# Serialize the Pool zero fills and give the first-layer row normalization its own semaphores

A Trainium2 kernel in raw Bass, reviewed for correctness before it was run.

## The reference

~~~python
import jax, jax.numpy as jnp
from jax import lax
import numpy as np
D_MODEL = 1024
BATCH = 1
SEQ = 256
DEPTH = 2
N_A_LAYERS = DEPTH // 2
N_B_LAYERS = DEPTH - N_A_LAYERS
RMS_EPS = 1e-6
RWKV_HEAD = 64
RWKV_HEADS = D_MODEL // RWKV_HEAD
LORA_DECAY = 64
LORA_AAA = 64
LORA_MV = 32
LORA_GATE = 160
LNX_EPS = 64e-5
ATT_HEAD = 64
HEADS_PER_GROUP = D_MODEL // ATT_HEAD
DILATED_GROUPS = ((128, 1), (512, 4), (2048, 16))
N_GROUPS = len(DILATED_GROUPS)
BLOCK = 128
ROPE_THETA = 10000.0
Q_WIDTH = N_GROUPS * HEADS_PER_GROUP * ATT_HEAD
O_WIDTH = HEADS_PER_GROUP * ATT_HEAD
D_FF = -(-8 * D_MODEL // (3 * 256)) * 256
kernel_name = "yoco_rwkv7_dilated_window_hybrid"
def rms_norm(x, g):
    x32 = x.astype(jnp.float32)
    y = x32 * lax.rsqrt(jnp.mean(x32 * x32, axis=-1, keepdims=True) + RMS_EPS)
    return (y * g.astype(jnp.float32)).astype(x.dtype)
def rope_tables(seq):
    inv = ROPE_THETA ** (-jnp.arange(0, ATT_HEAD, 2, dtype=jnp.float32) / ATT_HEAD)
    ang = jnp.arange(seq, dtype=jnp.float32)[:, None] * inv[None, :]
    return jnp.cos(ang), jnp.sin(ang)
def apply_rope(t, cos, sin):
    c = cos[None, :, None, None, :]
    s = sin[None, :, None, None, :]
    t32 = t.astype(jnp.float32)
    t1, t2 = jnp.split(t32, 2, axis=-1)
    return jnp.concatenate([t1 * c - t2 * s, t2 * c + t1 * s], axis=-1).astype(t.dtype)
def swiglu_ffn(x, norm_g, w_gu, w_down):
    h = rms_norm(x, norm_g)
    gate, up = jnp.split(h @ w_gu, 2, axis=-1)
    return (jax.nn.silu(gate) * up) @ w_down
def wkv7_scan(r, w, k, v, a, b):
    Bn, Sn, Hn, Nn = r.shape
    def step(state, inp):
        r_t, w_t, k_t, v_t, a_t, b_t = inp
        sa = jnp.einsum('bhij,bhj->bhi', state, a_t)
        state = (state * w_t[:, :, None, :] + sa[..., None] * b_t[:, :, None, :]
                 + v_t[..., None] * k_t[:, :, None, :])
        return state, jnp.einsum('bhij,bhj->bhi', state, r_t)
    xs = tuple(jnp.moveaxis(t, 1, 0) for t in (r, w, k, v, a, b))
    state0 = jnp.zeros((Bn, Hn, Nn, Nn), jnp.float32)
    _, out = lax.scan(step, state0, xs)
    return jnp.moveaxis(out, 0, 1)
def rwkv7_time_mix(x, v_first, norm_g, mu, w_r, w_k, w_v, w0, w1, w2, a0, a1, a2,
                   g1, g2, k_k, k_a, r_k, lnx_g, lnx_b, w_o, v_mix):
    Bn, Sn, Dn = x.shape
    f32 = jnp.float32
    h = rms_norm(x, norm_g)
    dx = jnp.pad(h, ((0, 0), (1, 0), (0, 0)))[:, :-1] - h
    xr, xw, xk, xv, xa, xg = (h + dx * mu[i] for i in range(6))
    r = xr @ w_r
    w = -jax.nn.softplus(-(w0 + jnp.tanh(xw @ w1) @ w2)) - 0.5
    k = xk @ w_k
    v = xv @ w_v
    if v_mix is None:
        v_first = v
    else:
        v0, v1, v2 = v_mix
        v = v + (v_first - v) * jax.nn.sigmoid(v0 + (xv @ v1) @ v2)
    a = jax.nn.sigmoid(a0 + (xa @ a1) @ a2)
    g = jax.nn.sigmoid(xg @ g1) @ g2
    heads = lambda t: t.astype(f32).reshape(Bn, Sn, RWKV_HEADS, RWKV_HEAD)
    kk = heads(k * k_k)
    kk = kk / jnp.maximum(jnp.sqrt(jnp.sum(kk * kk, axis=-1, keepdims=True)), 1e-12)
    k = k * (1.0 + (a - 1.0) * k_a)
    rh, kh, vh, ah = heads(r), heads(k), heads(v), heads(a)
    decay = jnp.exp(-jnp.exp(heads(w)))
    o = wkv7_scan(rh, decay, kh, vh, -kk, kk * ah)
    mean = jnp.mean(o, axis=-1, keepdims=True)
    var = jnp.mean(jnp.square(o - mean), axis=-1, keepdims=True)
    o = (o - mean) * lax.rsqrt(var + LNX_EPS)
    o = o.reshape(Bn, Sn, Dn) * lnx_g.astype(f32) + lnx_b.astype(f32)
    bonus = jnp.sum(rh * kh * r_k.astype(f32), axis=-1, keepdims=True) * vh
    y = (o + bonus.reshape(Bn, Sn, Dn)) * g.astype(f32)
    return y.astype(x.dtype) @ w_o, v_first
def dilated_window_attention(q, k, v, window, dilation):
    Bn, Sn, Hn, Dh = q.shape
    span = window // dilation
    L = Sn // dilation
    nblk = -(-L // BLOCK)
    Lp = nblk * BLOCK
    def to_blocks(t):
        t = t.reshape(Bn, L, dilation, Hn, Dh).transpose(0, 2, 1, 3, 4)
        t = jnp.pad(t, ((0, 0), (0, 0), (0, Lp - L), (0, 0), (0, 0)))
        return t.reshape(Bn, dilation, nblk, BLOCK, Hn, Dh)
    def with_prev(t):
        prev = jnp.pad(t, ((0, 0), (0, 0), (1, 0), (0, 0), (0, 0), (0, 0)))[:, :, :-1]
        return jnp.concatenate([prev, t], axis=3)
    qb = to_blocks(q)
    kc = with_prev(to_blocks(k))
    vc = with_prev(to_blocks(v))
    s = jnp.einsum('brnqhd,brnkhd->brnhqk', qb, kc,
                   preferred_element_type=jnp.float32) * (Dh ** -0.5)
    qi = jnp.arange(BLOCK)[:, None]
    kj = jnp.arange(2 * BLOCK)[None, :]
    dist = qi + BLOCK - kj
    nb = jnp.arange(nblk)[:, None, None]
    valid = (dist >= 0) & (dist <= span) & ((nb > 0) | (kj >= BLOCK))
    s = jnp.where(valid[None, None, :, None, :, :], s, -jnp.inf)
    m = jnp.max(s, axis=-1, keepdims=True)
    p = jnp.exp(s - m)
    den = jnp.sum(p, axis=-1, keepdims=True)
    o = jnp.einsum('brnhqk,brnkhd->brnqhd', p, vc.astype(jnp.float32))
    o = o / jnp.swapaxes(den, 3, 4)
    lse = jnp.swapaxes((m + jnp.log(den))[..., 0], 3, 4)
    o = o.reshape(Bn, dilation, Lp, Hn, Dh)[:, :, :L].transpose(0, 2, 1, 3, 4).reshape(Bn, Sn, Hn, Dh)
    lse = lse.reshape(Bn, dilation, Lp, Hn)[:, :, :L].transpose(0, 2, 1, 3).reshape(Bn, Sn, Hn)
    return o, lse
def shared_kv(x, kv_norm_g, w_kv, k_norm_g, cos, sin):
    Bn, Sn, _ = x.shape
    h = rms_norm(x, kv_norm_g)
    kv = (h @ w_kv).reshape(Bn, Sn, 2, N_GROUPS, HEADS_PER_GROUP, ATT_HEAD)
    k = apply_rope(rms_norm(kv[:, :, 0], k_norm_g[:, None, :]), cos, sin)
    return k, kv[:, :, 1]
def dilated_mixer(x, k_sh, v_sh, cos, sin, norm_g, w_q, q_norm_g, w_o):
    Bn, Sn, _ = x.shape
    h = rms_norm(x, norm_g)
    q = (h @ w_q).reshape(Bn, Sn, N_GROUPS, HEADS_PER_GROUP, ATT_HEAD)
    q = apply_rope(rms_norm(q, q_norm_g[:, None, :]), cos, sin)
    outs, lses = [], []
    for gi, (window, dilation) in enumerate(DILATED_GROUPS):
        o, l = dilated_window_attention(q[:, :, gi], k_sh[:, :, gi], v_sh[:, :, gi], window, dilation)
        outs.append(o)
        lses.append(l)
    alpha = jax.nn.softmax(jnp.stack(lses), axis=0)
    o = jnp.einsum('gbsh,gbshd->bshd', alpha, jnp.stack(outs))
    return o.reshape(Bn, Sn, O_WIDTH).astype(x.dtype) @ w_o
def setup_inputs(seed: int = 0) -> dict:
    key = jax.random.key(seed)
    ks = iter(jax.random.split(key, 64))
    D, NA, NB = D_MODEL, N_A_LAYERS, N_B_LAYERS
    nrm = lambda shape, scale: jax.random.normal(next(ks), shape, jnp.float32) * scale
    gain = lambda shape: 1.0 + nrm(shape, 0.02)
    return {
        "x": nrm((BATCH, SEQ, D), 1.0),
        "a_norm_g": gain((NA, D)),
        "a_mu": jax.random.uniform(next(ks), (NA, 6, D), jnp.float32),
        "a_w_r": nrm((NA, D, D), D ** -0.5),
        "a_w_k": nrm((NA, D, D), D ** -0.5),
        "a_w_v": nrm((NA, D, D), D ** -0.5),
        "a_w0": jax.random.uniform(next(ks), (NA, D), jnp.float32, -6.5, -1.5),
        "a_w1": nrm((NA, D, LORA_DECAY), D ** -0.5),
        "a_w2": nrm((NA, LORA_DECAY, D), 0.1 * LORA_DECAY ** -0.5),
        "a_a0": nrm((NA, D), 0.1),
        "a_a1": nrm((NA, D, LORA_AAA), D ** -0.5),
        "a_a2": nrm((NA, LORA_AAA, D), 0.5 * LORA_AAA ** -0.5),
        "a_v0": nrm((NA - 1, D), 0.1),
        "a_v1": nrm((NA - 1, D, LORA_MV), D ** -0.5),
        "a_v2": nrm((NA - 1, LORA_MV, D), 0.5 * LORA_MV ** -0.5),
        "a_g1": nrm((NA, D, LORA_GATE), D ** -0.5),
        "a_g2": nrm((NA, LORA_GATE, D), LORA_GATE ** -0.5),
        "a_k_k": 0.85 + nrm((NA, D), 0.05),
        "a_k_a": 1.0 + nrm((NA, D), 0.05),
        "a_r_k": -0.04 + nrm((NA, RWKV_HEADS, RWKV_HEAD), 0.02),
        "a_lnx_g": gain((NA, D)),
        "a_lnx_b": nrm((NA, D), 0.01),
        "a_w_o": nrm((NA, D, D), D ** -0.5),
        "kv_norm_g": gain((D,)),
        "w_kv": nrm((D, 2 * Q_WIDTH), D ** -0.5),
        "k_norm_g": gain((N_GROUPS, ATT_HEAD)),
        "b_norm_g": gain((NB, D)),
        "b_w_q": nrm((NB, D, Q_WIDTH), D ** -0.5),
        "b_q_norm_g": gain((NB, N_GROUPS, ATT_HEAD)),
        "b_w_o": nrm((NB, O_WIDTH, D), O_WIDTH ** -0.5),
        "f_norm_g": gain((DEPTH, D)),
        "f_w_gu": nrm((DEPTH, D, 2 * D_FF), D ** -0.5),
        "f_w_down": nrm((DEPTH, D_FF, D), D_FF ** -0.5),
    }
def reference(x, a_norm_g, a_mu, a_w_r, a_w_k, a_w_v, a_w0, a_w1, a_w2, a_a0, a_a1, a_a2,
              a_v0, a_v1, a_v2, a_g1, a_g2, a_k_k, a_k_a, a_r_k, a_lnx_g, a_lnx_b, a_w_o,
              kv_norm_g, w_kv, k_norm_g, b_norm_g, b_w_q, b_q_norm_g, b_w_o,
              f_norm_g, f_w_gu, f_w_down):
    cos, sin = rope_tables(x.shape[1])
    v_first = None
    k_sh = v_sh = None
    for layer in range(DEPTH):
        if layer < N_A_LAYERS:
            i = layer
            v_mix = None if i == 0 else (a_v0[i - 1], a_v1[i - 1], a_v2[i - 1])
            y, v_first = rwkv7_time_mix(
                x, v_first, a_norm_g[i], a_mu[i], a_w_r[i], a_w_k[i], a_w_v[i],
                a_w0[i], a_w1[i], a_w2[i], a_a0[i], a_a1[i], a_a2[i], a_g1[i], a_g2[i],
                a_k_k[i], a_k_a[i], a_r_k[i], a_lnx_g[i], a_lnx_b[i], a_w_o[i], v_mix)
            x = x + y
        else:
            j = layer - N_A_LAYERS
            x = x + dilated_mixer(x, k_sh, v_sh, cos, sin, b_norm_g[j], b_w_q[j],
                                  b_q_norm_g[j], b_w_o[j])
        x = x + swiglu_ffn(x, f_norm_g[layer], f_w_gu[layer], f_w_down[layer])
        if layer == N_A_LAYERS - 1:
            k_sh, v_sh = shared_kv(x, kv_norm_g, w_kv, k_norm_g, cos, sin)
    return x
_drawn_inputs = setup_inputs
def setup_inputs(seed=0):
    import zlib
    import numpy as np
    out = dict(_drawn_inputs(seed))
    spreads = {}
    factors = {'a_w1': 8.0,
     'a_w2': 8.0,
     'a_lnx_g': 5.291,
     'a_lnx_b': 8.0,
     'kv_norm_g': 8.0,
     'k_norm_g': 8.0,
     'b_norm_g': 8.0,
     'b_q_norm_g': 8.0,
     'f_norm_g': 2.877}
    for name, (base, spread) in spreads.items():
        noise = np.random.default_rng([zlib.crc32(name.encode()), seed]).standard_normal(out[name].shape)
        drawn = base * np.exp(spread * noise) if base else spread * noise
        out[name] = __import__('jax').numpy.asarray(drawn.astype(out[name].dtype))
    for name, factor in factors.items():
        out[name] = (out[name] * factor).astype(out[name].dtype)
    return out
~~~

## The kernel before

This version failed with a data race:

~~~text
RaceCondition: Serialization hazard (Pool instruction with Q7 core 4 writing SBUF partitions 64-79 then Pool instruction with Q7 core 0 writing SBUF partitions 64-79): the earlier instruction is Pool instruction #8 and engine Pool is only synchronized with Pool instructions through #7 when the current instruction issues; two Q7 cores both reading, or both writing, the same 16 SBUF partitions at the same time can corrupt data and hang the Pool engine (seen on trn2 hardware). Make the Pool engine wait for the earlier instruction's completion before it issues the current one.
Earlier instruction:
I-5508 :  PL Memset wait:S[dve_mix]>=3 out=[dt.float32@work_set:[[28000, 128], [1, 4096]]] mode=Const constant=0  update:S[pool_zeros]++1
Current instruction:
I-5510 :  PL Memset wait:S[pe_lora]>=3 out=[dt.float32@work_set+1803264:[[28000, 64], [128, 8], [1, 64]]] mode=Const constant=0  update:S[pool_zeros]++1
~~~

Parts that the change does not touch are left out, as marked.

~~~python
import math
import numpy as np
import concourse.bass as bass
from concourse import mybir
from contextlib import ExitStack
F32 = mybir.dt.float32
I32 = mybir.dt.int32
F32R = mybir.dt.float32r
ALU = mybir.AluOpType
ACT = mybir.ActivationFunctionType
AX = mybir.AxisListType
P = 128
D, T = 1024, 256
KT, RT = D // P, T // P
HD = 64
LW, LG = 64, 160
FF = -(-8 * D // (3 * 256)) * 256
NF = FF // P
GROUPS = ((128, 1), (512, 4), (2048, 16))
NG = len(GROUPS)
KAPPA = math.exp(-0.5)
RMS_EPS, LNX_EPS = 1e-6, 64e-5
LEVELS = 7
NEG = -1e30
SCALE = HD ** -0.5
ROWS = ["mu0", "mu1", "mu2", "mu3", "mu4", "mu5", "w0", "a0", "k_k", "k_a", "r_k", "lnx_g", "lnx_b", "norm_g"]
NR = len(ROWS)
# ... lines 28 to 57 left out
CONSTS = constants()
CAT = {}
# ... lines 60 to 63 left out
NCONST = _at
def program(nc, ins, out):
    ctx = ExitStack()
    with ctx:
        def sb(name, shape, dt=F32):
            return ctx.enter_context(nc.sbuf_tensor(name, shape, dt))
        def sem(name):
            return ctx.enter_context(nc.semaphore(name))
# ... lines 72 to 79 left out
        mhalf = sb("mhalf", [P, 16])
        small = sb("small", [P, 64])
        ring = sb("ring", [P, 6144])
        wmix = sb("wmix", [P, 4, KT * 256])
        WORK = 28000
# ... lines 85 to 91 left out
        work = first.enter_context(nc.sbuf_tensor("work", [P, WORK], F32))
# ... lines 93 to 104 left out
        bank = [ctx.enter_context(nc.psum_tensor(f"bank{i}", [P, 512], F32)) for i in range(3)]
        wide = ctx.enter_context(nc.psum_tensor("wide", [P, 1024], F32))
        bank += [wide[:, 0:512], wide[:, 512:1024]]
        bank += [ctx.enter_context(nc.psum_tensor(f"bank{i}", [P, 512], F32)) for i in range(5, 8)]
# ... lines 109 to 117 left out
        M = work[:, 0:8 * 512].rearrange("p (u m t) -> p u m t", u=8, m=4)
# ... lines 119 to 123 left out
        xs = [cv.take(KT * T, "p (k t) -> p k t", k=KT) for _ in range(3)]
        hn = cv.take(RT * D, "p (r d) -> p r d", r=RT)
        w1s = cv.take(KT * LW, "p (k n) -> p k n", k=KT)
        a1s = cv.take(KT * LW, "p (k n) -> p k n", k=KT)
# ... lines 128 to 167 left out
        BLK = (slice(0, HD), slice(HD, P))
        NGRP = D // 256
        WO_BANKS = (0, 1, 2, 7)
        EARLY = 3
        first.close()
        second = ExitStack()
        def sb2(name, shape, dt=F32):
            return second.enter_context(nc.sbuf_tensor(name, shape, dt))
        wsp = sb2("wsp", [P, 2, 2, 3072], F32R)
        hsp = sb2("hsp", [P, 2, KT * T], F32R)
        asp = sb2("asp", [P, 2, 2, T], F32R)
        fhn = sb2("fhn", [P, RT, D])
        sg = sb2("sg", [P, 2, T])
        am = sb2("am", [P, T])
        squared = sb2("squared", [P, D])
        PASSES = ((0, 0), (0, 1), (1, 0))
# ... lines 184 to 191 left out
        hkq = ctx.enter_context(nc.sbuf_tensor("hkq", [P, 2, 2, KT * T], F32R))
# ... lines 193 to 208 left out
        HALF = KT // 2 * NG * P
        UNITS, RAWS = 6, 3
        wpj = ctx.enter_context(nc.sbuf_tensor("wpj", [P, 2, 2, HALF], F32R))
# ... lines 212 to 226 left out
        def _(sp):
# ... lines 228 to 250 left out
                sp.dma_start(w2s[:, :], ins["a_w2"][0][:, bass.ds(c0, 256)]).then_inc(s_l2, 16)
                sp.dma_start(a2s[:, :], ins["a_a2"][0][:, bass.ds(c0, 256)]).then_inc(s_l2, 16)
                sp.dma_start(g2s[:, 0, :], ins["a_g2"][0][0:P, bass.ds(c0, 256)]).then_inc(s_l2, 16)
                sp.dma_start(g2s[0:LG - P, 1, :], ins["a_g2"][0][P:LG, bass.ds(c0, 256)]).then_inc(s_l2, 16)
                if it is not None:
                    sp.wait_ge(S("pe_wo"), it * 4)
                sp.dma_start(wmix[:, 3, :].rearrange("p (n d) -> p n d", n=2),
                             wo_rows[0 if it is None else it]).then_inc(s_wm[3], 16)
            load_mix(None)
            load_gain(1, ins["f_norm_g"][0])
            for it in range(1, NGRP):
                load_mix(it)
            def load_ffn(layer, f, b, n, first):
                gu = ins["f_w_gu"][layer].rearrange("(k p) (m n) -> p m k n", p=P, m=2)
                if not first:
                    sp.wait_ge(S("dve_gu_lo"), n)
                for m in range(2):
                    sp.dma_start(raw[b][:, 0:2048].rearrange("p (k m n) -> p k m n", k=KT, m=2)[:, :, m, :],
                                 gu[:, m, :, bass.ds(f * P, P)]).then_inc(s_gu[b], 16)
                if not first:
                    sp.wait_ge(S("dve_dn_lo"), n)
                sp.dma_start(raw[b][:, 2048:3072], ins["f_w_down"][layer][bass.ds(f * P, P), :]).then_inc(s_dn[b], 16)
            def ffn(layer):
                base = layer * NF
                for b in range(2):
                    load_ffn(layer, b, b, None, True)
                with sp.Fori(1, NF // 2) as i:
                    for b in range(2):
                        done = i * 2 + (base + b - 1)
                        load_ffn(layer, i * 2 + b, b, done, False)
            ffn(0)
            sp.wait_ge(S("dve_hn"), 2 * RT)
            load_gain(0, ins["kv_norm_g"])
            load_gain(1, ins["b_norm_g"][0])
            kvw = ins["w_kv"].rearrange("(k p) (m g n) -> p m k g n", p=P, m=2, g=NG)
            qw = ins["b_w_q"][0].rearrange("(k p) (g n) -> p k g n", p=P, g=NG)
            srcs = [kvw[:, 0], qw, kvw[:, 1]]
            def load_half(p, u, fresh):
                if not fresh:
                    sp.wait_ge(S("dve_w_lo"), p * UNITS + (u + 1 - RAWS))
                c0 = p * P
                k0 = u % 2 * (KT // 2)
                for g in range(NG):
                    sp.dma_start(rawh[u % RAWS].rearrange("p (k g n) -> p k g n", g=NG, n=P)[:, :, g, :],
                                 srcs[u // 2][:, k0:k0 + KT // 2, g, bass.ds(c0, P)]).then_inc(s_raw[u % RAWS], 16)
            sp.wait_ge(S("dve_gu_lo"), NF)
            sp.wait_ge(S("dve_dn_lo"), NF)
            for u in range(RAWS):
                load_half(0, u, True)
            sp.wait_ge(S("dve_ffn"), 4)
            for w, n in ((0, "k_norm_g"), (1, "b_q_norm_g")):
                src = ins[n] if w == 0 else ins[n][0]
                sp.dma_start(qkg[:, w], src.partition_broadcast(P)).then_inc(s_qkg, 16)
            for u in range(RAWS, UNITS):
                load_half(0, u, False)
            sp.dma_start(wo_v, ins["b_w_o"][0].rearrange("(k p) d -> p k d", p=P)).then_inc(s_wo, 16)
            with sp.Fori(1, KT) as p:
                for u in range(UNITS):
                    load_half(p, u, False)
            sp.wait_ge(S("dve_ahn"), 2 * RT)
            load_gain(0, ins["f_norm_g"][1])
            sp.wait_ge(S("dve_w_lo"), KT * UNITS)
            ffn(1)
            for r in range(RT):
                sp.wait_ge(S("dve_ffn"), 4 + 2 * (r + 1))
                sp.dma_start(out[0][r * P:(r + 1) * P, :], x[:, r, :]).then_inc(s_out, 16)
            sp.wait_ge(s_out, 16 * RT)
        @block.tensor
        def _(pe):
            def mm(o, a, b, start=True, stop=True):
                return pe.matmul(o, a, b, start=start, stop=stop)
            def turn_rows(src, n0):
                for r in range(RT):
                    pe.wait_ge(S(src[1]), n0 + r + 1)
                    for j in range(2):
                        for q in range(4):
                            k = 4 * j + q
                            m = pe.transpose(bank[2 * r + j][:, q * P:(q + 1) * P], src[0][:, r, k * P:(k + 1) * P], ident)
                        m.then_inc(S("pe_turned"), 1)
            pe.wait_ge(s_ident, 16)
            pe.wait_ge(s_rows, 16)
            for k in range(KT):
                m = pe.transpose(bank[7][:, k * NR:(k + 1) * NR], rows[0:NR, k * P:(k + 1) * P], ident[0:NR, 0:NR])
            m.then_inc(S("pe_par"), 1)
            for r in range(RT):
                pe.wait_ge(S(("dve_hn", "act_hn")[r]), 1)
                for j in range(2):
                    for q in range(4):
                        k = 4 * j + q
                        m = pe.transpose(bank[2 * r + j][:, q * P:(q + 1) * P], hn[:, r, k * P:(k + 1) * P], ident)
                    m.then_inc(S("pe_turned"), 1)
            pe.wait_ge(s_lora_g, 16)
            pe.wait_ge(S("act_turned"), 2)
            pe.wait_ge(S("dve_turned"), 2)
            for k in range(KT):
                if k % (KT // 2) == 0:
                    pe.wait_ge(S("dve_xs"), k // (KT // 2) + 1)
                mm(bank[2][:, 0:T], g1s[:, k, 0:P], xs[2][:, k, :], k == 0, k == KT - 1)
            for k in range(KT):
                m = mm(bank[3][0:LG - P, 0:T], g1s[:, k, P:LG], xs[2][:, k, :], k == 0, k == KT - 1)
            m.then_inc(S("pe_lora"), 1)
            pe.wait_ge(s_lora, 32)
            pe.wait_ge(S("dve_xs"), 3)
            for k in range(KT):
                m = mm(bank[0][0:LW, 0:T], w1s[:, k, :], xs[0][:, k, :], k == 0, k == KT - 1)
            m.then_inc(S("pe_lora"), 1)
            pe.wait_ge(S("dve_xs"), 4)
            for k in range(KT):
                m = mm(bank[1][0:LW, 0:T], a1s[:, k, :], xs[1][:, k, :], k == 0, k == KT - 1)
            m.then_inc(S("pe_lora"), 1)
            def project(b, i, src, name, quarters=range(4)):
                for n, k0 in ((v // 2, v % 2 * (KT // 2)) for v in quarters):
                    for k in range(k0, k0 + KT // 2):
                        w = wmix[:, i, :].rearrange("p (k n) -> p k n", k=KT)[:, k, n * P:(n + 1) * P]
                        m = mm(bank[b][:, n * T:(n + 1) * T], w, src[:, k, :], k == 0, k == KT - 1)
                if 3 in quarters:
                    m.then_inc(S(name), 1)
# ... lines 368 to 511 left out
                pe.wait_ge(S("act_z"), it * 2 + 2)
                pe.wait_ge(S("act_U"), it * 2 + 2)
                for u in range(4):
                    m = mm(hcols(bank[5], u), Us[:, 4 + u, :], hcols(Zs, u))
                m.then_inc(S("pe_uu"), 1)
                next_keys(3)
                pe.wait_ge(S("act_uu"), it * 2 + 2)
                for n in range(2):
                    mm(bank[6][:, n * P:(n + 1) * P], ar[:, n, 1, 1, :], St[:, n, :], True, False)
                    for h in range(2):
                        u = 2 * n + h
                        hh = slice(h * HD, (h + 1) * HD)
                        o = hcols(bank[6], u)
                        mm(o, M[:, 4 + u, 3, :], Vn[:, 1, n, hh], False, False)
                        m = mm(o, M[:, 4 + u, 1, :], UUs[:, 1, n, hh], False, h == 1)
                m.then_inc(S("pe_o"), 1)
            pe.wait_ge(s_wm[1], 16)
            pe.wait_ge(S("dve_mix"), 1)
            project(7, 1, xk, "pe_k")
            pe.wait_ge(S("act_lora"), 4)
            pe.wait_ge(S("dve_mix"), 3)
            pe.wait_ge(s_const, 16)
            group(0, behind=False)
            for it in range(1, NGRP):
                group(it, ahead=it < NGRP - 1)
            turn_output(NGRP, [0])
            product_o(NGRP, [0])
            turn_output(NGRP, [1], 3)
            product_o(NGRP, [1], 1)
            def ffn(layer):
                base = layer * NF
                turn_rows((fhn, "dve_hn"), RT * (1 + layer))
                pe.wait_ge(S("dve_hsp"), 4 * (layer + 1))
                def gate_up(f, b, b_free=True):
                    pe.wait_ge(S("dve_gu_lo"), f + (base + 1))
                    if b_free:
                        pe.wait_ge(S("dve_act"), f + (base - 1))
                    for m_ in range(2):
                        o = bank[4 + b][:, m_ * T:(m_ + 1) * T]
                        for k in range(KT):
                            for n, (sw, sh) in enumerate(PASSES):
                                m = mm(o, gus[b][:, sw, k, m_, :], hparts[:, sh, k, :],
                                       k == 0 and n == 0, k == KT - 1 and n == 2)
                    m.then_inc(S("pe_gu"), 1)
                def down(f, b, first=False, last=False):
                    pe.wait_ge(S("dve_act"), f + (base + 1))
                    pe.wait_ge(S("dve_dn_lo"), f + (base + 1))
                    for r in range(RT):
                        for j in range(2):
                            for n, (sa_, sw) in enumerate(PASSES):
                                m = mm(bank[2 * r + j], asp[:, b, sa_, r * P:(r + 1) * P],
                                       dns[b][:, sw, j * 512:(j + 1) * 512], first and n == 0, last and n == 2)
                            if last:
                                m.then_inc(S("pe_sums"), 1)
                    if not last:
                        m.then_inc(S("pe_dn"), 1)
                gate_up(0, 0, False)
                gate_up(1, 1, False)
                down(0, 0, first=True)
                gate_up(2, 0)
                down(1, 1)
                with pe.Fori(1, NF // 2 - 1) as i:
                    gate_up(2 * i + 1, 1)
# ... lines 575 to 582 left out
            pe.wait_ge(S("dve_ffn"), 4)
            turn_rows((ahn, "dve_ahn"), 0)
            for r in range(RT):
                pe.wait_ge(S("dve_ahn"), RT + r + 1)
# ... lines 587 to 592 left out
            def heads(p, b):
# ... lines 594 to 656 left out
                A, B = p is not None, b is not None
# ... lines 658 to 668 left out
                if B: weigh(3)
                if A: project_half(5)
                if A: turn_qk(1, 0); turn_qk(1, 1)
                if B: turn_out()
            heads(0, None)
            with pe.Fori(1, KT) as p:
                heads(p, p - 1)
            heads(None, KT - 1)
            pe.wait_ge(s_wo, 16)
            pe.wait_ge(S("act_oT"), KT)
            for r in range(RT):
                for j in range(2):
                    for k in range(KT):
                        m = mm(bank[2 * r + j], oT[:, k, r * P:(r + 1) * P], wo_v[:, k, j * 512:(j + 1) * 512], k == 0, k == KT - 1)
                    m.then_inc(S("pe_awo"), 1)
            ffn(1)
        @block.scalar
        def _(act):
            def A(o, i, f, **k):
                return act.activation(o, i, f, **k)
            def squares(n, scratch, rows_ready=None, count=0):
                for r in range(RT):
                    if n == 0:
                        act.wait_ge(s_x[r], 16)
                    if rows_ready:
                        act.wait_ge(S(rows_ready), count + 2 * (r + 1))
                    if n or r:
                        act.wait_ge(S("act_ss"), n * RT + r)
                    A(scratch, x[:, r, :], ACT.Square, accum_out=small[:, r:r + 1]).then_inc(S("act_ss"), 1)
            squares(0, scratch0)
            act.wait_ge(S("pool_rs"), 2)
            A(hn[:, 1, :], x[:, 1, :], ACT.Copy, scale=small[:, 5:6]).then_inc(S("act_hn"), 1)
            act.wait_ge(S("dve_par"), 1)
            for r in range(RT):
                act.wait_ge(S("pe_turned"), 2 * r + 2)
                for q in range(4):
                    m = A(hT[:, 4 + q, r * P:(r + 1) * P], bank[2 * r + 1][:, q * P:(q + 1) * P], ACT.Copy, scale=par[:, 4 + q, NR - 1:NR])
                m.then_inc(S("act_turned"), 1)
            act.wait_ge(S("pe_lora"), 1)
            A(tg[:, 0, :], bank[2][:, 0:T], ACT.Sigmoid).then_inc(S("act_lora"), 1)
            A(tg[0:LG - P, 1, :], bank[3][0:LG - P, 0:T], ACT.Sigmoid).then_inc(S("act_lora"), 1)
            act.wait_ge(S("pe_lora"), 2)
            A(tw[0:LW, :], bank[0][0:LW, 0:T], ACT.Tanh).then_inc(S("act_lora"), 1)
            act.wait_ge(S("pe_lora"), 3)
            A(ta[0:LW, :], bank[1][0:LW, 0:T], ACT.Copy).then_inc(S("act_lora"), 1)
            def pgc(n, name):
                i = ROWS.index(name)
                return pg[:, n, i:i + 1]
            def square_output(it, c):
                act.wait_ge(S("dve_oc"), it * 2 + (c - 1))
                A(osq[:, c * T:(c + 1) * T], oc[:, c * T:(c + 1) * T], ACT.Square).then_inc(S("act_osq"), 1)
            def group(it, behind=True):
                if behind:
                    square_output(it, 1)
                act.wait_ge(S("dve_pg"), it + 1)
                act.wait_ge(S("pe_z"), it * 2 + 1)
                for n in range(2):
                    m = A(sz[:, n, :], bank[0][:, n * T:(n + 1) * T], ACT.Sigmoid, bias=pgc(n, "w0"))
                m.then_inc(S("act_sz"), 1)
                act.wait_ge(S("pe_z"), it * 2 + 2)
                for n in range(2):
                    m = A(sa[:, n, :], bank[1][:, n * T:(n + 1) * T], ACT.Sigmoid, bias=pgc(n, "a0"))
                m.then_inc(S("act_sa"), 1)
# ... lines 732 to 734 left out
                for n in range(2):
                    A(kkr[:, n, :], bank[7][:, n * T:(n + 1) * T], ACT.Copy, scale=pgc(n, "k_k"))
                    m = A(sq[:, n, :], bank[7][:, n * T:(n + 1) * T], ACT.Square, scale=pgc(n, "k_k"))
                m.then_inc(S("act_sq"), 1)
                act.wait_ge(S("dve_G"), it + 1)
                A(E1[:, :, :], Gc[:, :, :], ACT.Exp, scale=-KAPPA).then_inc(S("act_E"), 1)
                A(En.rearrange("p (q t) -> p q t", q=4), Gc[:, :, 1:129], ACT.Exp, scale=KAPPA).then_inc(S("act_E"), 1)
                A(gsm[:, 2:4], gsm[:, 0:2], ACT.Exp, scale=-KAPPA).then_inc(S("act_E"), 1)
                act.wait_ge(S("dve_ssm"), it + 1)
                A(nrm, rn, ACT.Sqrt).then_inc(S("act_nrm"), 1)
                act.wait_ge(S("pe_g"), it + 1)
                if behind:
                    act.wait_ge(S("dve_y"), it)
                A(gT, bank[5], ACT.Copy).then_inc(S("act_g"), 1)
                act.wait_ge(S("pe_tk"), it + 1)
                A(kPn.rearrange("p n i -> p (n i)"), bank[1][:, 0:256], ACT.Copy)
                A(bPn.rearrange("p n i -> p (n i)"), bank[1][:, 256:512], ACT.Copy).then_inc(S("act_kn"), 1)
                act.wait_ge(S("pe_v"), it + 1)
                A(vT, bank[6], ACT.Copy).then_inc(S("act_v"), 1)
                act.wait_ge(S("pe_tv"), it + 1)
                A(Vn.rearrange("p c n i -> p (c n i)"), bank[6], ACT.Copy).then_inc(S("act_vn"), 1)
                act.wait_ge(S("pe_z0"), it + 1)
                A(Zs, bank[6][:, 0:256], ACT.Copy).then_inc(S("act_z"), 1)
                lo, up = BLK
                for q in range(2):
                    act.wait_ge(S("pe_T"), it * 2 + q + 1)
                    A(Tc[lo, 4 * q:4 * q + 4, :], bank[4 + q][lo, 0:256].rearrange("p (u t) -> p u t", u=4), ACT.Copy).then_inc(S("act_T"), 1)
                for q in range(2):
                    act.wait_ge(S("pe_U"), it * 12 + 11 + q)
                    A(Us[lo, 4 * q:4 * q + 4, up], bank[2 + q][lo, 0:256].rearrange("p (u t) -> p u t", u=4), ACT.Copy).then_inc(S("act_U"), 1)
                for c in range(2):
                    if c == 1:
                        act.wait_ge(S("pe_z1"), it + 1)
                        A(Zs, bank[4][:, 0:256], ACT.Copy).then_inc(S("act_z"), 1)
                    act.wait_ge(S("pe_uu"), it * 2 + c + 1)
                    A(UUs[:, c, :, :].rearrange("p n i -> p (n i)"), bank[(1, 5)[c]][:, 0:256], ACT.Copy).then_inc(S("act_uu"), 1)
                square_output(it + 1, 0)
            group(0, behind=False)
            for it in range(1, NGRP):
                group(it)
            square_output(NGRP, 1)
            def ffn(layer):
                base = layer * NF
                def gu_hi(f, b, n):
                    act.wait_ge(s_gu[b], n * 32)
                    A(wsp[:, b, 0, 0:2048], raw[b][:, 0:2048], ACT.Copy).then_inc(S("act_gu_hi"), 1)
                def dn_hi(f, b, n, used=True):
                    act.wait_ge(s_dn[b], n * 16)
                    if used:
                        act.wait_ge(S("pe_dn"), f + (layer * (NF - 1) - 1))
                    A(wsp[:, b, 0, 2048:3072], raw[b][:, 2048:3072], ACT.Copy).then_inc(S("act_dn_hi"), 1)
                def silu(f, b):
                    act.wait_ge(S("pe_gu"), f + (base + 1))
                    A(sg[:, b, :], bank[4 + b][:, 0:T], ACT.Silu).then_inc(S("act_sg"), 1)
                n0 = layer * (NF // 2)
                gu_hi(0, 0, n0 + 1)
                gu_hi(1, 1, n0 + 1)
                dn_hi(0, 0, n0 + 1, False)
                squares((1, 3)[layer], squared[:, :], ("dve_xadd", "dve_awo")[layer], (4 * NGRP - 4, 0)[layer])
                for r in range(RT):
                    for j in range(2):
                        act.wait_ge(S("pe_turned"), (4, 16)[layer] + 2 * r + j + 1)
                        A(hparts[:, 0, 4 * j:4 * j + 4, r * P:(r + 1) * P],
                          bank[2 * r + j].rearrange("p (q t) -> p q t", q=4), ACT.Copy).then_inc(S("act_hsp"), 1)
                def tile(f, b, n, n2, more=True, used=True):
                    silu(f, b)
# ... lines 801 to 812 left out
            def rows_hi(parts, b0, n0):
                for i in range(4):
                    act.wait_ge(S("pe_turned"), n0 + i + 1)
                    r, j = i // 2, i % 2
                    A(parts[:, 0, 4 * j:4 * j + 4, r * P:(r + 1) * P],
                      bank[b0 + i].rearrange("p (q t) -> p q t", q=4), ACT.Copy).then_inc(S("act_aturned"), 1)
            def half_hi(p, u, used=True):
                act.wait_ge(s_raw[u % RAWS], p * (32 * 3) + 16 * NG * (u // RAWS + 1))
                if used:
                    act.wait_ge(S("pe_half"), p * (2 * UNITS) + 2 * (u - 1))
                A(wpj[:, u % 2, 0, :], rawh[u % RAWS], ACT.Copy).then_inc(S("act_w_hi"), 1)
            half_hi(0, 0, False)
            half_hi(0, 1, False)
# ... lines 826 to 828 left out
            def heads(p, b, follow=True):
                def copy_raw(w, r):
                    act.wait_ge(S("pe_half"), p * (2 * UNITS) + (4 * w + r + 3))
                    A(akr[:, 2 * w + r, :], bank[r][:, 0:384], ACT.Copy).then_inc(S("act_raw"), 1)
                def square(w, r):
                    act.wait_ge(S("act_raw"), p * 4 + (2 * w + r + 1))
# ... lines 835 to 837 left out
                def probs(i):
                    r = i % 2
                    n = NG * (r + 1) * P
                    act.wait_ge(S("dve_nm"), b * 4 + (i + 1))
                    A(pr[:, r, 0:n], pr[:, r, 0:n], ACT.Exp, bias=asm[:, 4 + i:5 + i], scale=SCALE,
                      accum_out=asm[:, 8 + i:9 + i]).then_inc(S("act_p"), 1)
                def copy_p(i):
                    r = i % 2
                    act.wait_ge(S("pe_pT"), b * 4 + (i + 1))
                    n = NG * (r + 1) * P
                    m = A(pT[:, r, 0:min(n, 512)], bank[5][:, 0:min(n, 512)], ACT.Copy)
                    if n > 512:
                        m = A(pT[:, r, 512:n], bank[6][:, 0:n - 512], ACT.Copy)
                    m.then_inc(S("act_pT"), 1)
                def copy_qk(w, dst):
                    for r in range(RT):
                        act.wait_ge(S("pe_qkT"), p * 4 + (2 * w + r + 1))
                        A(dst[:, :, r * P:(r + 1) * P], bank[5 + r][:, 0:384].rearrange("p (g t) -> p g t", g=3),
                          ACT.Copy).then_inc(S("act_qkT"), 1)
                def copy_v(r):
                    act.wait_ge(S("pe_half"), p * (2 * UNITS) + (r + 11))
                    A(Vs[:, r, :], bank[r][:, 0:384], ACT.Copy).then_inc(S("act_Vs"), 1)
                def scale_out():
                    act.wait_ge(S("pe_o2"), b + 1)
                    act.wait_ge(S("dve_rden"), b + 1)
                    for i in range(4):
                        h, r = i // 2, i % 2
                        A(ao[:, r, h * HD:(h + 1) * HD], bank[7][:, i * HD:(i + 1) * HD], ACT.Copy,
                          scale=asm[:, 12 + i:13 + i]).then_inc(S("act_ao"), 1)
                X, B = p is not None, b is not None
                if X: half_hi(p, 2)
# ... lines 869 to 884 left out
                if B:
                    act.wait_ge(S("pe_oT"), b + 1)
                    dst = oT[:, bass.ds(b, 1), :].rearrange("p k t -> p (k t)")
                    A(dst, bank[7][:, 256:512], ACT.Copy).then_inc(S("act_oT"), 1)
            heads(0, None)
            with act.Fori(1, KT - 1) as p:
# ... lines 891 to 895 left out
        def _(dve):
# ... lines 897 to 911 left out
                        self.n += 1
                    else:
                        self.k += 1
                def sync(self):
                    if self.it is None:
                        dve.wait_ge(chain, self.n)
                    else:
                        dve.wait_ge(chain, self.it * self.per + (self.n + self.k))
                def end(self, count):
                    assert self.k == self.per, (self.k, self.per)
                    self.n += count * self.per
                    self.it = None
            q = Seq()
            def step(m):
                q.mark(m)
                q.sync()
            step(dve.memset(onec[:, :], 1.0))
            dve.memset(mhalf[:, :], -0.5).then_inc(S("dve_mhalf"), 1)
            def scale_rows(o, gi, count, r, name):
                dve.wait_ge(s_gain[gi], count)
                stt(o[:, r, :], x[:, r, :], small[:, 4 + r:5 + r], gain[:, gi, :], ALU.mult, ALU.mult).then_inc(S(name), 1)
            def norm(n, o, name, gi, count):
                for r in range(RT):
                    dve.wait_ge(S("act_ss"), n * RT + r + 1)
                    dve.tensor_scalar(small[:, 2 + r:3 + r], small[:, r:r + 1], 1.0 / D, RMS_EPS, ALU.mult, ALU.add).then_inc(S("dve_ms"), 1)
                    dve.wait_ge(S("pool_rs"), n * RT + r + 1)
                    scale_rows(o, gi, count, r, name)
            for r in range(RT):
                dve.wait_ge(S("act_ss"), r + 1)
                dve.tensor_scalar(small[:, 2 + r:3 + r], small[:, r:r + 1], 1.0 / D, RMS_EPS, ALU.mult, ALU.add).then_inc(S("dve_ms"), 1)
            dve.wait_ge(S("pool_rs"), 1)
            dve.tensor_scalar(hn[:, 0, :], x[:, 0, :], small[:, 4:5], None, ALU.mult).then_inc(S("dve_hn"), 1)
            dve.wait_ge(S("pe_par"), 1)
            dve.tensor_copy(par[:, :, :], bank[7][:, 0:KT * NR].rearrange("p (k n) -> p k n", k=KT)).then_inc(S("dve_par"), 1)
            dve.wait_ge(S("dve_par"), 1)
            ka = ROWS.index("k_a")
            step(dve.tensor_scalar(omk[:, :], par[:, :, ka], -1.0, 1.0, ALU.mult, ALU.add))
            for r in range(RT):
                dve.wait_ge(S("pe_turned"), 2 * r + 1)
                for k in range(4):
                    m = dve.tensor_scalar(hT[:, k, r * P:(r + 1) * P], bank[2 * r][:, k * P:(k + 1) * P], par[:, k, NR - 1:NR], None, ALU.mult)
                m.then_inc(S("dve_turned"), 1)
            dve.wait_ge(S("dve_turned"), 2)
            def difference(k0):
                ks = slice(k0, k0 + KT // 2)
                dve.tensor_scalar(dT[:, ks, 0:1], hT[:, ks, 0:1], -1.0, None, ALU.mult)
                step(tt(dT[:, ks, 1:T], hT[:, ks, 0:T - 1], hT[:, ks, 1:T], ALU.subtract))
            def mix(i, dst, name, k0=0, n=KT):
                for k in range(k0, k0 + n):
                    m = stt(dst[:, k, :], dT[:, k, :], par[:, k, i:i + 1], hT[:, k, :], ALU.mult, ALU.add)
                m.then_inc(S(name), 1)
            difference(0)
            mix(5, xs[2], "dve_xs", 0, KT // 2)
            dve.wait_ge(S("act_turned"), 2)
            difference(KT // 2)
            mix(5, xs[2], "dve_xs", KT // 2, KT // 2)
            mix(1, xs[0], "dve_xs")
            mix(4, xs[1], "dve_xs")
            for i, dst in ((2, xk), (0, xr), (3, xv)):
                mix(i, dst, "dve_mix")
            dve.wait_ge(S("pe_lora"), 3)
            step(dve.memset(Gs[:, :, 0:1], 0.0))
            dve.wait_ge(s_const, 16)
# ... lines 975 to 1013 left out
            def group(it, behind=True):
# ... lines 1015 to 1064 left out
                if not behind:
                    dve.wait_ge(S("pool_zeros"), 2)
                for u in range(8):
                    dve.wait_ge(S("pe_mats"), it * 8 + (u + 1))
# ... lines 1069 to 1129 left out
            add_output(NGRP, [2, 3])
            def ffn(layer):
                base = layer * NF
                norm((1, 3)[layer], fhn, "dve_hn", (1, 0)[layer], (16, 32)[layer])
                def product(f, b, later=True):
                    if later:
# ... lines 1136 to 1140 left out
                for r in range(RT):
                    for j in range(2):
                        dve.wait_ge(S("act_hsp"), 4 * layer + 2 * r + j + 1)
                        part = [hparts[:, s_, 4 * j:4 * j + 4, r * P:(r + 1) * P] for s_ in range(2)]
                        low_part(part[1], bank[2 * r + j].rearrange("p (q t) -> p q t", q=4), part[0], "dve_hsp")
# ... lines 1146 to 1152 left out
                q.start(None, 0)
                tile(0, 0, later=layer > 0)
                tile(1, 1)
                with dve.Fori(1, NF // 2 - 1) as i:
# ... lines 1157 to 1162 left out
                for i in range(4):
                    dve.wait_ge(S("pe_sums"), 4 * layer + i + 1)
                    xv_ = x[:, i // 2, (i % 2) * 512:(i % 2 + 1) * 512]
                    tt(xv_, bank[i], xv_, ALU.add).then_inc(S("dve_ffn"), 1)
# ... lines 1167 to 1191 left out
            def heads(p, b, follow=True):
# ... lines 1193 to 1224 left out
                X, B = p is not None, b is not None
# ... lines 1226 to 1234 left out
                    dve.reciprocal(asm[:, 12:16], asm[:, 8:12]).then_inc(S("dve_rden"), 1)
                if X and follow: half_lo(p + 1, 0); half_lo(p + 1, 1)
            MARKS = 8
            marks = q.n
            heads(0, None)
            assert q.n - marks == MARKS, q.n - marks
            with dve.Fori(1, KT - 1) as p:
                q.start(p - 1, MARKS)
                heads(p, p - 1)
            q.end(KT - 2)
            heads(KT - 1, KT - 2, follow=False)
            heads(None, KT - 1)
            gu_lo(0, 0, NF)
            for i in range(4):
                dve.wait_ge(S("pe_awo"), i + 1)
                xv_ = x[:, i // 2, (i % 2) * 512:(i % 2 + 1) * 512]
                tt(xv_, bank[i], xv_, ALU.add).then_inc(S("dve_awo"), 1)
            ffn(1)
        @block.gpsimd
        def _(pool):
            pool.wait_ge(S("dve_mhalf"), 1)
            def root(dst, src, n):
                return pool.tensor_tensor(dst, src, mhalf[:, 0:n], ALU.pow)
            def norm_root(n):
                for r in range(RT):
                    pool.wait_ge(S("dve_ms"), n * RT + r + 1)
                    root(small[:, 4 + r:5 + r], small[:, 2 + r:3 + r], 1).then_inc(S("pool_rs"), 1)
            norm_root(0)
            pool.wait_ge(S("dve_mix"), 3)
            pool.memset(work[:, 0:8 * 512], 0.0).then_inc(S("pool_zeros"), 1)
            pool.wait_ge(S("pe_lora"), 3)
            pool.memset(Us[HD:P, :, 0:HD], 0.0).then_inc(S("pool_zeros"), 1)
            for it in range(NGRP):
                for c in range(2):
                    pool.wait_ge(S("dve_var"), it * 2 + (c + 1))
                    root(gsm[:, 40 + 4 * c:44 + 4 * c], gsm[:, 32 + 4 * c:36 + 4 * c], 4).then_inc(S("pool_ors"), 1)
            norm_root(1)
            norm_root(2)
            with pool.Fori(0, KT) as p:
                for j in range(4):
                    pool.wait_ge(S("dve_av"), p * 4 + j + 1)
                    root(asm[:, 32:38], asm[:, 24:30], 6).then_inc(S("pool_ars"), 1)
            norm_root(3)
ROW_INPUTS = ["a_mu", "a_w0", "a_a0", "a_k_k", "a_k_a", "a_r_k", "a_lnx_g", "a_lnx_b", "a_norm_g"]
INS = ["x", "a_w_r", "a_w_k", "a_w_v", "a_w1", "a_w2", "a_a1", "a_a2", "a_g1", "a_g2", "a_w_o", "kv_norm_g", "w_kv", "k_norm_g",
       "b_norm_g", "b_w_q", "b_q_norm_g", "b_w_o", "f_norm_g", "f_w_gu", "f_w_down"]
def kernel(**inputs):
    import concourse.bacc as bacc
    from concourse.bass_utils import run_bass_kernel_spmd
    nc = bacc.Bacc("TRN2", target_bir_lowering=False, num_devices=1)
    arrays, args = {}, {}
    table = np.concatenate([CONSTS[n] for n in CAT], 1)
    rows = np.concatenate([np.asarray(inputs[n]).reshape(-1, D) for n in ROW_INPUTS], 0)
    for name in INS + ["const", "rows"]:
        a = {"const": table, "rows": rows}.get(name)
        if a is None:
            a = np.ascontiguousarray(inputs[name])
        arrays[f"in_{name}"] = a
        args[name] = nc.dram_tensor(f"in_{name}", a.shape, mybir.dt.from_np(a.dtype), kind="ExternalInput").ap()
    out = nc.dram_tensor("out", (1, T, D), F32, kind="ExternalOutput").ap()
    program(nc, args, out)
    r = run_bass_kernel_spmd(nc, [arrays], core_ids=[0])
    return r.results[0]["out"]
~~~

## The change

The Pool engine clears the matrix area `M` and the lower-left blocks of `Us` early, in place of work elsewhere. It now waits for each fill to complete before its next instruction, so that no two Q7 cores work on the same partitions at once. The two rows of the first RMS norm, split between VectorE and ScalarE, signal on `dve_hn0` and `act_hn0`. `dve_hn` then counts only the two feed-forward norms, and its waits are renumbered to match.

~~~diff
--- before.py
+++ after.py
@@ -278,9 +278,9 @@
                     for b in range(2):
                         done = i * 2 + (base + b - 1)
                         load_ffn(layer, i * 2 + b, b, done, False)
             ffn(0)
-            sp.wait_ge(S("dve_hn"), 2 * RT)
+            sp.wait_ge(S("dve_hn"), RT)
             load_gain(0, ins["kv_norm_g"])
             load_gain(1, ins["b_norm_g"][0])
             kvw = ins["w_kv"].rearrange("(k p) (m g n) -> p m k g n", p=P, m=2, g=NG)
             qw = ins["b_w_q"][0].rearrange("(k p) (g n) -> p k g n", p=P, g=NG)
@@ -332,9 +332,9 @@
             for k in range(KT):
                 m = pe.transpose(bank[7][:, k * NR:(k + 1) * NR], rows[0:NR, k * P:(k + 1) * P], ident[0:NR, 0:NR])
             m.then_inc(S("pe_par"), 1)
             for r in range(RT):
-                pe.wait_ge(S(("dve_hn", "act_hn")[r]), 1)
+                pe.wait_ge(S(("dve_hn0", "act_hn0")[r]), 1)
                 for j in range(2):
                     for q in range(4):
                         k = 4 * j + q
                         m = pe.transpose(bank[2 * r + j][:, q * P:(q + 1) * P], hn[:, r, k * P:(k + 1) * P], ident)
@@ -539,9 +539,9 @@
             turn_output(NGRP, [1], 3)
             product_o(NGRP, [1], 1)
             def ffn(layer):
                 base = layer * NF
-                turn_rows((fhn, "dve_hn"), RT * (1 + layer))
+                turn_rows((fhn, "dve_hn"), RT * layer)
                 pe.wait_ge(S("dve_hsp"), 4 * (layer + 1))
                 def gate_up(f, b, b_free=True):
                     pe.wait_ge(S("dve_gu_lo"), f + (base + 1))
                     if b_free:
@@ -696,9 +696,9 @@
                         act.wait_ge(S("act_ss"), n * RT + r)
                     A(scratch, x[:, r, :], ACT.Square, accum_out=small[:, r:r + 1]).then_inc(S("act_ss"), 1)
             squares(0, scratch0)
             act.wait_ge(S("pool_rs"), 2)
-            A(hn[:, 1, :], x[:, 1, :], ACT.Copy, scale=small[:, 5:6]).then_inc(S("act_hn"), 1)
+            A(hn[:, 1, :], x[:, 1, :], ACT.Copy, scale=small[:, 5:6]).then_inc(S("act_hn0"), 1)
             act.wait_ge(S("dve_par"), 1)
             for r in range(RT):
                 act.wait_ge(S("pe_turned"), 2 * r + 2)
                 for q in range(4):
@@ -939,9 +939,9 @@
             for r in range(RT):
                 dve.wait_ge(S("act_ss"), r + 1)
                 dve.tensor_scalar(small[:, 2 + r:3 + r], small[:, r:r + 1], 1.0 / D, RMS_EPS, ALU.mult, ALU.add).then_inc(S("dve_ms"), 1)
             dve.wait_ge(S("pool_rs"), 1)
-            dve.tensor_scalar(hn[:, 0, :], x[:, 0, :], small[:, 4:5], None, ALU.mult).then_inc(S("dve_hn"), 1)
+            dve.tensor_scalar(hn[:, 0, :], x[:, 0, :], small[:, 4:5], None, ALU.mult).then_inc(S("dve_hn0"), 1)
             dve.wait_ge(S("pe_par"), 1)
             dve.tensor_copy(par[:, :, :], bank[7][:, 0:KT * NR].rearrange("p (k n) -> p k n", k=KT)).then_inc(S("dve_par"), 1)
             dve.wait_ge(S("dve_par"), 1)
             ka = ROWS.index("k_a")
@@ -1262,9 +1262,11 @@
             norm_root(0)
             pool.wait_ge(S("dve_mix"), 3)
             pool.memset(work[:, 0:8 * 512], 0.0).then_inc(S("pool_zeros"), 1)
             pool.wait_ge(S("pe_lora"), 3)
+            pool.wait_ge(S("pool_zeros"), 1)
             pool.memset(Us[HD:P, :, 0:HD], 0.0).then_inc(S("pool_zeros"), 1)
+            pool.wait_ge(S("pool_zeros"), 2)
             for it in range(NGRP):
                 for c in range(2):
                     pool.wait_ge(S("dve_var"), it * 2 + (c + 1))
                     root(gsm[:, 40 + 4 * c:44 + 4 * c], gsm[:, 32 + 4 * c:36 + 4 * c], 4).then_inc(S("pool_ors"), 1)
~~~

## The check

The check is the build for the chip, then a run in the instruction-level simulator with its race detector on. The run must end, and the outputs must be finite and agree with the reference within bounds. The ways it can end:

A. it passes
B. a data race: two accesses to the same memory (SBUF, PSUM or DRAM) that nothing orders, a PSUM bank conflict among them
C. a semaphore race: a wait that different increments can meet, or an increment or clear that is not ordered with a wait and can change what the wait sees
D. deadlock or hang: instructions wait on each other for ever, whether the build finds the cycle, the simulator stops, or the run times out
E. NaN or inf turns up in an output or on the way
F. wrong values: finite, but they differ from the reference by more than the check allows
G. a read of memory that was never written or still holds another tile's data, or an access out of bounds
H. the build refuses the kernel: no space, an operand or instruction that the hardware rules do not allow, or a check of the builder such as low-precision accumulation
I. the chip stops the program with an error

## The review, before the run

**Pool ordering.** The reported hazard was between a fill on all 128 partitions and a fill that starts at partition 64. In the second fill core 0 serves partitions 64-79, which core 4 serves in the first.
- The new `pool.wait_ge(S("pool_zeros"), 1)` can only be met by the first fill, the only increment issued by then.
- The report says Pool was already synchronized through #7, so waiting on #8 leaves nothing earlier open.
- `pool.wait_ge(S("pool_zeros"), 2)` protects the next `root` on `gsm[:, ...]`, where core 4 serves partitions 64-79 again.
- All other Pool work (`small`, `gsm`, `asm`, `mhalf`) starts at partition 0, so each core stays on its own partitions.

The waits follow program order and each fill increments on completion. The fills wait on `dve_mix` and `pe_lora`, which precede every wait on Pool zeros. No cycle appears.

**Consumers of the zeros.** VectorE waits `pool_zeros` >= 2 in group 0, before its `pe_mats` loop. PE reaches `M` and `Us` through later VectorE or ScalarE increments, so the order carries over. ScalarE's visible `Us` writes are `Us[lo, ..., up]`, disjoint from the cleared `Us[HD:P, :, 0:HD]`.

**Old contents under the fills.** `Us` starts at column 11264 (1803264 - 64*28000). `xs` fills 11264-17408 and `hn` 17408-19456, so `Us` lies on the first half of `xs[0]`. That half is written by VectorE, read by PE after `dve_xs` >= 3, and PE later raises `pe_lora` to 3, which the fill awaits. The `M` fill waits for all three mixes; the failed run issued it without a report.

**`dve_hn` counts.** Before the change there was 1 increment from the prologue plus 2 per feed-forward norm, 5 in all. PE wanted 3, 4 and then 5, 6, so a deadlock stood behind the race.
- Now the prologue uses `dve_hn0` and `act_hn0`, one increment and one wait of 1 each.
- `norm(..., fhn, "dve_hn", ...)` gives 2 per layer. `turn_rows((fhn, "dve_hn"), RT * layer)` waits for 1, 2 and then 3, 4.
- SP waits for `RT` = 2 before reloading `gain[1]`, exactly when both rows of layer 0 have read it.

**Banks at the lower threshold.** `dve_hn` >= 1 follows `add_output(NGRP, [2, 3])` in VectorE order. The banks that `turn_rows` overwrites have therefore been drained. In layer 1 the `dve_awo` adds precede the norm in the same way.

**Neighbouring counts.**
- `pe_turned`: 4 in the prologue, 4 in ffn(0), 8 in attention, 4 in ffn(1). ScalarE's offsets 4 and 16 fit.
- `s_gain`: bank 1 reaches 16 then 32, and bank 0 reaches 16 then 32. The norm counts 16 and 32 fit.
- `act_ss`, `dve_ms` and `pool_rs` advance by 2 per norm. ScalarE waits `pool_rs` >= 2 for row 1.
- `dve_xadd` thresholds 14 and 16 match four adds in each of four groups.
- `dve_oc` waits are 2*it and 2*it+1, ending at 8.

**Numerics and layout.** The mu order is right: `xs` 0/1/2 are w, a, g, and `xk`, `xr`, `xv` use 2, 0, 3. The gain enters at `hT` through the last `par` column, matching `ROWS`. The change alters no arithmetic.

**Build.** The net cost is one more semaphore name. `S` is not shown; a fixed name list would refuse the new names, though free use of names suggests creation on demand.

**Least trust.** The scan groups after the zero fills, up to the reuse of `work` by `wsp` and `fhn`. The last run stopped before any of that, and much of it is not shown. A stale count like the old `dve_hn` one, or a leftover `dve_hn` wait in hidden lines, would surface there. ScalarE's first `wsp` write covers the first half of `M`; it follows the wait on `dve_oc` >= 8, which implies PE has finished with `M`.

Chances: A 0.67, B 0.12, C 0.03, D 0.07, E 0.02, F 0.05, G 0.02, H 0.02, I 0.00.

Forecast: A.

## The result

The version passed the check. It also gave the right result on a Trainium2 chip.

## Why

**The two zero fills.** The earlier run decides this place. It had only `pool.wait_ge(S("pe_lora"), 3)` between the fills, and the detector stopped it. In the fill of `work[:, 0:8 * 512]`, core 4 writes partitions 64-79. In the fill of `Us[HD:P, :, 0:HD]`, which starts at partition 64, core 0 writes those same partitions.

The wait on `pe_lora` says nothing about Pool's own fill, because PE raises that semaphore without waiting for `pool_zeros`. The new `pool.wait_ge(S("pool_zeros"), 1)` can only be met by the first fill's completion increment. The version with that line passed.

**The next Pool instruction.** `pool.wait_ge(S("pool_zeros"), 2)` stands between the second fill and the first `root` on `gsm`. A `root` on all partitions would again give partitions 64-79 to core 4. Whether this wait was needed is not settled. VectorE waits `pool_zeros` >= 2 in group 0, and if the `dve_var` increments follow that wait, Pool's wait on `dve_var` already covers the fill. No run with only one of the two new waits is shown.

**No cycle from the new waits.** The fills need `dve_mix` >= 3 and `pe_lora` >= 3. VectorE gives the mixes before its wait on `pool_zeros`, and PE gives the three `pe_lora` increments before its first group. Each new wait follows, in Pool's order, the fill that meets it.

**`dve_hn` counts.** In the earlier version the prologue raised `dve_hn` once, and the norm of `ffn(0)` raised it twice, so it stood at 3. The consequence was not run, because the race came first. By count:
- PE, in `turn_rows` of `ffn(0)`, would stop at row 1 on `dve_hn` >= 4.
- VectorE, past its norm, would wait for the third `act_hsp`. ScalarE gives that only after `pe_turned` >= 7, which PE had not reached.
- The fourth `dve_hn` increment lies in `ffn(1)`, later in VectorE's code.
- SP would stand in the load loop of its own `ffn(0)`, waiting for `dve_gu_lo` or `dve_dn_lo` from a VectorE that has stopped. Its later wait, `dve_hn` >= `2 * RT`, also asks for 4.

Now the prologue uses `dve_hn0` and `act_hn0`, each with one increment and one wait for 1. `dve_hn` rises 2 per feed-forward norm. PE waits for 1, 2 and then 3, 4 through `RT * layer`, and SP waits for `RT` = 2.

**The slip that was close.** Lowering the thresholds while leaving the prologue increment on `dve_hn` would have exchanged one fault for another. PE's wait for 1 would be met by the prologue, before `fhn` row 0 exists. SP's wait for 2 would by count be met after one row of the norm, so it would no longer cover row 1's read of `gain[1]`, which `load_gain(1, ins["b_norm_g"][0])` overwrites. SP comes to that wait after its `ffn(0)` loads, which themselves wait on VectorE, so the overwrite need not come too early. Neither was run. The rename and the two renumbered waits, one on SP and one in PE's `turn_rows` call, belong together.

**Banks at the lower threshold.** `turn_rows` overwrites banks 0-3. VectorE's norm follows `add_output(NGRP, [2, 3])` in program order, and in `ffn(1)` it follows the `dve_awo` adds. A `dve_hn` increment therefore implies that those adds were issued, and the detector reported nothing there.

**What the evidence leaves open.** The pass shows that the scan groups, the feed-forward layers and the attention hold together. It does not show by which hidden lines they do so. The exact placement of `Us` over the first half of `xs[0]` rests on the printed offset and on hidden lines of the carve.

## On a chip

The version also gave the right result on a Trainium2 chip, so the pass was confirmed there, though no count of runs is shown. A simulator pass alone leaves open the real timing between Q7 cores: the Trainium skill, in "GPSIMD Engine Reference", says that consecutive Pool instructions are no barrier between the cores and that stale reads were measured on trn2.

## The review in hindsight

The forecast was right. Two steps decided it. The first was that `pool.wait_ge(S("pool_zeros"), 1)` "can only be met by the first fill, the only increment issued by then". The second was the recount of `dve_hn`, which found "1 increment from the prologue plus 2 per feed-forward norm" in the old code and matched the new waits 1, 2 and 3, 4 to the new increments. That recount also explained why an edit to semaphore names came along with a fix for a Pool race.

One question was left unasked. The review says the wait for 2 "protects the next `root`", which holds, without asking whether Pool's wait on `dve_var` already orders that instruction through VectorE's own wait on `pool_zeros`. The outcome does not depend on it.

The claim that "a deadlock stood behind the race" follows from the count but was never run.

## What to carry to other kernels

When two Pool instructions in a row start at different partitions, work out which Q7 core serves which partitions, and put a wait on the first one's completion between them; a wait on another engine's semaphore helps only if the increment that meets it is itself ordered after the first instruction's completion. When a semaphore's increments are moved or split, add up its increments from the kernel's start and check every wait on every engine against the new totals. A race report stops the run at its first finding, so count the semaphores that come later as well.
